# Decoder stack with windowed pooling, attention variants, gated feed-forward and routed experts

A Trainium2 kernel in Tile, and a series of changes to it. Each change is traced through the code, then its result is given.

The kernel runs 256 tokens of width 1024 through `block1`, which holds attention with pooling, a gated feed-forward and a gated embedding, and then through `nsa`, `mla` and the expert layers of `moe`. Most weights arrive by DMA into the nine-slot `ring` pool, and `mm3` forms most large products from three matmuls over `F32R` high and low parts. PSUM holds two tags, `acc` and `mm`, of four one-bank slots each. Without a tag, `ps()` returns `mm`, or alternates between the two while `self.both` is true. Dependencies between tiles, and the release of a slot before its next tile is written, order the engines; no semaphore is written by hand.

## The inputs

The reference program's inputs, by name, type and shape:

~~~text
x: float32 [1, 256, 1024]
p: float32 [1, 1, 256, 256]
rel_bias: float32 [32, 8]
g_mix_pre: float32 [1, 1024]
g_mix_post: float32 [1, 1024]
g_ffn_pre: float32 [1, 1024]
g_ffn_post: float32 [1, 1024]
w_in: float32 [1, 1024, 2048]
w_pool: float32 [1, 4, 128, 128]
pool_scale: float32 [1, 512]
w_out: float32 [1, 1024, 1024]
w_up: float32 [1, 1024, 5632]
conv_w: float32 [1, 3, 2816]
conv_b: float32 [1, 2816]
w_down: float32 [1, 2816, 1024]
w_ple: float32 [1, 256, 1024]
w_ple_gate: float32 [1, 1024, 1024]
mem_2: float32 [1, 256, 1024]
positions_2: int32 [1, 256]
nsa_w_in_2: float32 [1, 1024, 2596]
nsa_cmp_pe_2: float32 [1, 2, 32, 64]
nsa_cmp_w1_2: float32 [1, 2, 2048, 128]
nsa_cmp_w2_2: float32 [1, 2, 128, 64]
mla_w_in_2: float32 [1, 1024, 672]
mla_q_norm_2: float32 [1, 256]
mla_w_uq_2: float32 [1, 256, 1152]
mla_kv_norm_2: float32 [1, 128]
mla_w_ukv_2: float32 [1, 128, 1536]
conv_w_in_2: float32 [0, 1024, 1792]
conv_b_in_2: float32 [0, 1536]
conv_dw_w_2: float32 [0, 31, 768]
conv_dw_b_2: float32 [0, 768]
conv_ln_g_2: float32 [0, 768]
conv_ln_b_2: float32 [0, 768]
mem_w_kv_2: float32 [2, 1024, 512]
w_out_2: float32 [2, 1024, 1024]
ln_g_2: float32 [2, 2, 1024]
ln_b_2: float32 [2, 2, 1024]
moe_w_grp_2: float32 [2, 1024, 4]
moe_b_grp_2: float32 [2, 4]
moe_w_exp_2: float32 [2, 1024, 16]
moe_b_exp_2: float32 [2, 16]
moe_w_gate_2: float32 [2, 16, 1024, 512]
moe_w_up_2: float32 [2, 16, 1024, 512]
moe_w_down_2: float32 [2, 16, 512, 1024]
~~~

## The kernel

This version passes the check below. Parts that the changes do not touch are left out, as marked.

~~~python
import math
from contextlib import ExitStack
import numpy as np
import concourse.bass as bass
import concourse.tile as tile
from concourse import mybir
from concourse.bass import ds
F32 = mybir.dt.float32
F32R = mybir.dt.float32r
BF = mybir.dt.bfloat16
I32 = mybir.dt.int32
AF = mybir.ActivationFunctionType
OP = mybir.AluOpType
AX = mybir.AxisListType
S = 256
D = 1024
NEG = -1.0e30
ALPHA = 4.0 ** 0.25
RING = 9
CAP = 64
def _columns(parts):
    at, c = {}, 0
    for name, a in parts:
        at[name] = (c, c + a.shape[1])
        c += a.shape[1]
    return at, np.ascontiguousarray(np.concatenate([a for _, a in parts], 1).astype(np.float32))
def _rel_bucket(n):
    n = np.maximum(n, 0)
    nf = np.maximum(n, 1).astype(np.float32)
    large = 16 + (np.log(nf / np.float32(16)) / np.float32(math.log(8.0)) * np.float32(16)).astype(np.int32)
    return np.where(n < 16, n, np.minimum(large, 31))
# ... lines 32 to 73 left out
CAT, CBLOB, BUCKETS = _constants()
def _cols(v, k):
    return np.ascontiguousarray(v.reshape(k, 128).T)
def _layout(i):
# ... lines 78 to 80 left out
    for l in range(2):
        rb[:20, l] = np.concatenate([f("moe_b_grp_2")[l], f("moe_b_exp_2")[l]])
        w = np.concatenate([f("moe_w_grp_2")[l], f("moe_w_exp_2")[l]], 1)
        rw.append(w.reshape(8, 128, 20).transpose(1, 0, 2).reshape(128, 160))
    pe = f("nsa_cmp_pe_2")[0].reshape(2, 16, 128).transpose(2, 0, 1).reshape(128, 32)
    at, vecs = _columns([
# ... lines 87 to 91 left out
    a = {
        "cblob": CBLOB, "buckets": BUCKETS, "vecs": vecs,
        "x": f("x")[0], "xT": f("x")[0].T, "pT": f("p")[0, 0].T, "memT": f("mem_2")[0].T,
        "positions": f("positions_2").astype(np.int32), "rel_bias": f("rel_bias"),
        "rows": np.concatenate([f("g_mix_post"), f("g_ffn_post"), f("ln_g_2").reshape(4, D), f("ln_b_2").reshape(4, D)], 0),
        "w_in": f("w_in")[0], "w_pool": f("w_pool")[0], "w_out": f("w_out")[0], "w_up": f("w_up")[0],
# ... lines 98 to 104 left out
ROW = {"g_mix_post": 0, "g_ffn_post": 1}
class K:
    def __init__(self, es, tc, A, vat, dbg):
        self.es, self.tc, self.nc, self.A, self.vat, self.dbg = es, tc, tc.nc, A, vat, dbg
        self.ring = es.enter_context(tc.tile_pool(name="ring", bufs=RING))
        self.keep = es.enter_context(tc.tile_pool(name="keep", bufs=1))
        self.PS = es.enter_context(tc.tile_pool(name="ps", bufs=4, space=bass.MemoryType.PSUM))
        self.dram = es.enter_context(tc.tile_pool(name="dram", bufs=1, space=bass.MemoryType.DRAM))
        self.small = es.enter_context(tc.tile_pool(name="small", bufs=8))
        self.ptb = 2
        self.nps = 0
        self.both = True
    def show(self, name, ap):
        if name in self.dbg:
            self.nc.sync.dma_start(self.dbg[name], ap)
    def ps(self, tag=None):
        if tag is None:
            self.nps += 1
            tag = "acc" if self.both and self.nps % 2 else "mm"
        return self.PS.tile([128, 512], F32, name="ps_" + tag, tag=tag)
    def load(self, src, shape):
        t = self.ring.tile(shape, F32, name="ring", tag="ring")
        self.nc.sync.dma_start(t, src)
        return t
    def chunk(self, w, r0, nr, c0, ncol):
        return self.load(w[r0:r0 + nr, c0:c0 + ncol].rearrange("(k p) f -> p k f", p=128), [128, nr // 128, ncol])
    def c(self, name):
        a, b = CAT[name]
        return self.cst[:, a:b]
    def v(self, name, i=None, n=1):
        a, b = self.vat[name]
        return self.vecs[:, a:b] if i is None else self.vecs[:, a + i:a + i + n]
    def split(self, src, view=None, n=1024):
        nc = self.nc
        hi = self.ws.tile([128, n], F32R, name="whi", tag="whi")
        lo = self.ws.tile([128, n], F32R, name="wlo", tag="wlo")
# ... lines 141 to 144 left out
    def mm3(self, out, lhs, rhs, start, stop):
        mm = self.nc.tensor.matmul
        mm(out, lhs[0], rhs[0], start=start, stop=False)
        mm(out, lhs[0], rhs[1], start=False, stop=False)
        mm(out, lhs[1], rhs[0], start=False, stop=stop)
    def rsqrt(self, v, n):
        nc = self.nc
        i = self.small.tile([128, n], I32, name="rs_i")
        t = self.small.tile([128, n], F32, name="rs_t")
        r = self.small.tile([128, n], F32, name="rs_r")
# ... lines 155 to 167 left out
    def rms_r(self, ss, n, dim, eps):
        m = self.small.tile([128, n], F32, name="ms")
        self.nc.vector.tensor_scalar(m, ss, 1.0 / dim, eps, op0=OP.mult, op1=OP.add)
        return self.rsqrt(m, n)
    def transposed(self, src, evac):
        for k2 in range(4):
            p = self.ps()
            for j in range(2):
                for t in range(2):
                    k = 2 * k2 + j
                    self.nc.tensor.transpose(p[:, j * 256 + t * 128:j * 256 + t * 128 + 128],
                                             src[:, t, k * 128:(k + 1) * 128], self.ident)
            for j in range(2):
                evac(2 * k2 + j, p[:, j * 256:(j + 1) * 256])
    def row_bcast(self, pool, row, name):
        t = pool.tile([128, D], F32, name=name)
        r = self.A["rows"][row:row + 1, :]
        self.nc.gpsimd.dma_start(t, bass.AP(tensor=r.tensor, offset=r.offset, ap=[[0, 128], [1, D]]))
        return t
    def setup(self):
        nc, A, keep = self.nc, self.A, self.keep
        self.cst = keep.tile([128, CBLOB.shape[1]], F32, name="cst")
        self.vecs = keep.tile([128, A["vecs"].shape[1]], F32, name="vecs")
        nc.gpsimd.dma_start(self.vecs, A["vecs"])
        nc.gpsimd.dma_start(self.cst, A["cblob"])
        self.ident = self.c("ident")
        self.ones = keep.tile([128, 128], F32, name="ones")
        nc.vector.memset(self.ones, 1.0)
        self.identb = keep.tile([128, 128], BF, name="identb")
        nc.vector.tensor_copy(self.identb, self.ident)
        self.causalb = keep.tile([128, 128], BF, name="causalb")
        nc.vector.tensor_copy(self.causalb, self.c("causal"))
        self.act = self.es.enter_context(self.tc.tile_pool(name="act", bufs=1))
        self.xres = self.es.enter_context(self.tc.tile_pool(name="xres", bufs=1))
    def act_tile(self):
        t = self.act.tile([128, 2, 8, S], F32R, name="actT", tag="actT")
        return t[:, 0], t[:, 1]
    def softmax_pair(self, sc, nk, coef=None, bias=None, scale=1.0):
        nc = self.nc
        P = self.aw.tile([128, 2, 256], F32, name="prob", tag="prob", bufs=4)
        nm = self.small.tile([128, 2], F32, name="nm")
        sm = self.small.tile([128, 2], F32, name="sm")
        if bias is not None:
            nc.vector.scalar_tensor_tensor(P[:, :, :nk], sc, scale, bias, op0=OP.mult, op1=OP.add)
            nc.vector.tensor_reduce(nm, P[:, :, :nk], axis=AX.X, op=OP.max, negate=True)
            src, s = P[:, :, :nk], 1.0
        else:
            nc.vector.tensor_reduce(nm, sc, axis=AX.X, op=OP.max, negate=True)
            nc.vector.tensor_scalar(nm, nm, scale, None, op0=OP.mult)
            src, s = sc, scale
        for i in range(2):
            nc.scalar.activation(P[:, i, :nk], src[:, i], AF.Exp, bias=nm[:, i:i + 1], scale=s,
                                 accum_out=sm[:, i:i + 1])
        nc.vector.reciprocal(sm, sm)
        if coef is not None:
            nc.vector.tensor_mul(sm, sm, coef)
        for i in range(2):
            nc.vector.tensor_scalar(P[:, i, :nk], P[:, i, :nk], sm[:, i:i + 1], None, op0=OP.mult)
        return P
    def prob_t(self, P, nkt, PT, slot):
        nc = self.nc
        p = self.ps()
        for i in range(2):
            for kt in range(nkt):
                c = (i * nkt + kt) * 128
                nc.tensor.transpose(p[:, c:c + 128], P[:, i, kt * 128:(kt + 1) * 128], self.ident)
        pv = p[:, :2 * nkt * 128].rearrange("p (i k q) -> p i k q", i=2, k=nkt)
        if nkt == 1:
            nc.vector.tensor_copy(PT[:, :, slot(0)], pv[:, :, 0])
        elif slot(1) - slot(0) == 1:
            nc.scalar.copy(PT[:, :, slot(0):slot(0) + 2], pv)
        else:
            nc.scalar.copy(PT[:, :, slot(0)], pv[:, :, 0])
            nc.vector.tensor_copy(PT[:, :, slot(1)], pv[:, :, 1])
    def mixT_out(self, p, j, dst):
        self.nc.scalar.copy(dst[0][:, j], p[:, :S])
        self.nc.vector.tensor_sub(dst[1][:, j], p[:, :S], dst[0][:, j])
    def block1(self):
        nc, A, tc = self.nc, self.A, self.tc
        es = ExitStack()
        self.ws = es.enter_context(tc.tile_pool(name="ws", bufs=2))
        x = self.xres.tile([128, 2, D], F32, name="x", tag="x")
        mx = ExitStack()
        pm = mx.enter_context(tc.tile_pool(name="mixer", bufs=1))
        pt = mx.enter_context(tc.tile_pool(name="mixtmp", bufs=2))
        self.aw = pt
        xT = pm.tile([128, 8, S], F32, name="xT", tag="xT")
        nc.sync.dma_start(xT, A["xT"].rearrange("(k p) t -> p k t", p=128))
        h = self.act_tile()
        relb = pm.tile([33, 8], F32, name="relb")
        nc.vector.memset(relb, 1.0)
        nc.gpsimd.dma_start(relb[:32], A["rel_bias"])
        bk = pm.tile([33, 384], F32, name="bk")
        nc.gpsimd.dma_start(bk, A["buckets"])
        pb = self.ps()
        nc.tensor.matmul(pb[:8, :384], relb, bk, start=True, stop=True)
        tab = pm.tile([8, 384], F32, name="tab")
        nc.vector.tensor_copy(tab, pb[:8, :384])
        scr = self.dram.tile([8, 384], F32, name="scr")
        nc.gpsimd.dma_start(scr, tab)
        skew = self.dram.tile([128, 8, 384], F32, name="skew")
        nc.gpsimd.dma_start(skew, bass.AP(tensor=scr.tensor, offset=scr.offset, ap=[[0, 128], [384, 8], [1, 384]]))
        bias = pm.tile([128, 8, S], F32, name="bias")
        nc.gpsimd.dma_start(bias, bass.AP(tensor=skew.tensor, offset=skew.offset + 127, ap=[[8 * 384 - 1, 128], [384, 8], [1, S]]))
        sq = pm.tile([128, 8, S], F32, name="sq", tag="kz")
        pr = self.ps()
        for k in range(8):
            g = self.v("g_mix_pre", k)
            nc.scalar.activation(h[0][:, k], xT[:, k], AF.Copy, scale=g)
            nc.vector.scalar_tensor_tensor(h[1][:, k], xT[:, k], g, h[0][:, k], op0=OP.mult, op1=OP.subtract)
            nc.vector.tensor_mul(sq[:, k], xT[:, k], xT[:, k])
            nc.tensor.matmul(pr[:, :S], self.ones, sq[:, k], start=(k == 0), stop=(k == 7))
        R = pm.tile([128, S], F32, name="R")
        r_tok = pm.tile([128, 2], F32, name="r_tok")
# ... lines 282 to 285 left out
        for t in range(2):
            nc.tensor.transpose(pr2[:, t * 128:(t + 1) * 128], R[:, t * 128:(t + 1) * 128], self.ident)
            nc.vector.tensor_copy(r_tok[:, t:t + 1], pr2[:, t * 128:t * 128 + 1])
        def proj(c0, evac):
            for c in range(2):
                w = self.chunk(A["w_in"], 0, D, c0 + 256 * c, 256)
                for j in range(2):
                    wv = self.split(w[:, :, j * 128:(j + 1) * 128], lambda a: a.rearrange("p (k f) -> p k f", k=8))
                    p = self.ps()
                    for k in range(8):
                        self.mm3(p[:, :S], (wv[0][:, k], wv[1][:, k]), (h[0][:, k], h[1][:, k]), k == 0, k == 7)
                    evac(2 * c + j, p[:, :S])
        q = pm.tile([128, 4, S], F32, name="q")
        kz = pm.tile([128, 8, S], F32, name="kz", tag="kz")
        nc.gpsimd.memset(kz, 0.0)
        v = pm.tile([128, 2, 512], F32, name="v")
        proj(512, lambda j, p: nc.vector.tensor_mul(q[:, j], p, R))
        def k_evac(j, p):
            for s in range(2):
                r = slice(64 * s, 64 * s + 64)
                nc.vector.tensor_mul(kz[r, 2 * j + s], p[r], R[r])
        proj(1024, k_evac)
        pv = [self.ps() for _ in range(2)]
        for c in range(2):
            w = self.chunk(A["w_in"], 512 * c, 512, 1536, 512)
            for kk in range(2):
                wv = self.split(w[:, 2 * kk:2 * kk + 2], lambda a: a.rearrange("p (k f) -> p k f", k=2))
                for j in range(2):
                    k = 4 * c + 2 * kk + j
# ... lines 315 to 319 left out
        outs = []
        self.both = False
        for j in range(4):
            PT = pt.tile([128, 2, 3, 128], F32, name="PT", tag="PT", bufs=self.ptb)
            for qt in range(2):
                nk = 128 * (qt + 1)
                s = self.ps()
                sv = s.rearrange("p (i k) -> p i k", i=2)[:, :, :nk]
                nc.tensor.matmul(sv, q[:, j, qt * 128:qt * 128 + 128], kz[:, 2 * j:2 * j + 2, :nk], start=True, stop=True)
                P = self.softmax_pair(sv, nk, bias=bias[:, 2 * j:2 * j + 2, (128 - 128 * qt):], scale=0.125)
                self.prob_t(P, qt + 1, PT, (lambda kt: 0) if qt == 0 else (lambda kt: 1 + kt))
            o = self.ps("acc")
            self.pv(o, PT, [v[:, :, (2 * j + s) * 64:(2 * j + s) * 64 + 64] for s in range(2)])
            outs.append(o)
        u = pm.tile([128, 4, S], F32, name="u")
        proj(0, lambda j, p: nc.vector.tensor_mul(u[:, j], p, R))
        self.show("u", u)
        mixT = self.act_tile()
        for j in range(4):
            self.mixT_out(outs[j], 4 + j, mixT)
        self.both = True
        wp = pm.tile([128, 4, 128], F32, name="wp")
        nc.gpsimd.dma_start(wp, A["w_pool"].rearrange("g c d -> c g d"))
        for g in range(4):
            w_ = 2 << g
            cur, width = u[:, g], 1
            while width < w_:
                nxt = pt.tile([128, S], F32, name="win", tag="win")
# ... lines 348 to 352 left out
            pl = pt.tile([128, S], F32, name="pl", tag="pl")
            nc.vector.scalar_tensor_tensor(pl, cur, 1.0 / w_, u[:, g], op0=OP.mult, op1=OP.subtract)
            pp = self.ps()
            nc.tensor.matmul(pp[:, :S], wp[:, g], pl, start=True, stop=True)
            sc = self.v("pool_scale", g)
            nc.scalar.activation(mixT[0][:, g], pp[:, :S], AF.Copy, scale=sc)
            nc.vector.scalar_tensor_tensor(mixT[1][:, g], pp[:, :S], sc, mixT[0][:, g], op0=OP.mult, op1=OP.subtract)
        self.show("mixT", mixT[0].bitcast(F32))
        nc.gpsimd.dma_start(x, A["x"].rearrange("(t p) d -> p t d", p=128))
        gpost = self.row_bcast(pm, 0, "gpost")
        Y = self.out_proj(A["w_out"], mixT)
        self.rms_residual(pt, x, Y, gpost)
        self.show("x1", x)
        mx.close()
        fx = ExitStack()
        pf = fx.enter_context(tc.tile_pool(name="ffn", bufs=1))
        pg = fx.enter_context(tc.tile_pool(name="ffntmp", bufs=2))
        xn = pf.tile([128, 2, D], F32, name="xn")
        for t in range(2):
            ss = self.small.tile([128, 1], F32, name="ss")
            nc.scalar.activation(xn[:, t], x[:, t], AF.Square, accum_out=ss)
            r = self.rms_r(ss, 1, D, 1e-6)
            nc.vector.tensor_scalar(xn[:, t], x[:, t], r, None, op0=OP.mult)
        h = self.act_tile()
        def evac(k, p):
            g = self.v("g_ffn_pre", k)
            nc.scalar.activation(h[0][:, k], p, AF.Copy, scale=g)
            nc.vector.scalar_tensor_tensor(h[1][:, k], p, g, h[0][:, k], op0=OP.mult, op1=OP.subtract)
        self.transposed(xn, evac)
        gpost = self.row_bcast(pf, 1, "gpost")
        self.both = False
        Y = [[self.ps("acc") for _ in range(2)] for _ in range(2)]
        for c in range(11):
            wg = self.chunk(A["w_up"], 0, D, 256 * c, 256)
            wu = self.chunk(A["w_up"], 0, D, 2816 + 256 * c, 256)
            ah = pg.tile([128, 2, S], F32R, name="ah")
            al = pg.tile([128, 2, S], F32R, name="al")
            for j in range(2):
                ft = 2 * c + j
                pgv = []
                for w in (wg, wu):
                    wv = self.split(w[:, :, j * 128:(j + 1) * 128], lambda a: a.rearrange("p (k f) -> p k f", k=8))
                    p = self.ps()
                    for k in range(8):
                        self.mm3(p[:, :S], (wv[0][:, k], wv[1][:, k]), (h[0][:, k], h[1][:, k]), k == 0, k == 7)
                    pgv.append(p)
                pgt, pvl = pgv
                cv = pg.tile([128, S], F32, name="cv")
                nc.scalar.activation(cv, pgt[:, :S], AF.Identity, scale=self.v("conv_w", 44 + ft), bias=self.v("conv_b", ft))
                nc.vector.scalar_tensor_tensor(cv[:, 1:], pgt[:, :S - 1], self.v("conv_w", 22 + ft), cv[:, 1:], op0=OP.mult, op1=OP.add)
                nc.vector.scalar_tensor_tensor(cv[:, 2:], pgt[:, :S - 2], self.v("conv_w", ft), cv[:, 2:], op0=OP.mult, op1=OP.add)
                ge = pg.tile([128, S], F32, name="ge")
# ... lines 405 to 417 left out
        self.both = True
        self.rms_residual(pg, x, Y, gpost)
        self.show("x2", x)
        fx.close()
        self.rope_tables()
        ex = ExitStack()
        pe = ex.enter_context(tc.tile_pool(name="ple", bufs=1))
        pTr = pe.tile([128, 2, S], F32, name="pTr")
        nc.gpsimd.dma_start(pTr, A["pT"].rearrange("(k p) t -> p k t", p=128))
        ph = pe.tile([128, 2, S], F32R, name="ph")
        pl = pe.tile([128, 2, S], F32R, name="pl")
        nc.scalar.copy(ph, pTr)
        nc.vector.tensor_sub(pl, pTr, ph)
        pw = pe.tile([128, 2, D], F32, name="pw")
        wple = self.chunk(A["w_ple"], 0, 256, 0, D)
        PW = [[self.ps() for _ in range(2)] for _ in range(2)]
# ... lines 434 to 440 left out
        for t in range(2):
            for n in range(2):
                nc.scalar.copy(pw[:, t, n * 512:(n + 1) * 512], PW[t][n])
        h = self.act_tile()
        def evac2(k, p):
            nc.scalar.copy(h[0][:, k], p)
            nc.vector.tensor_sub(h[1][:, k], p, h[0][:, k])
        self.transposed(x, evac2)
        Z = self.out_proj(A["w_ple_gate"], h)
        for t in range(2):
            for n in range(2):
                ns = slice(n * 512, n * 512 + 512)
                sg = pe.tile([128, 512], F32, name="sg", bufs=2)
# ... lines 454 to 460 left out
    def pv(self, o, PT, vs):
        mm = self.nc.tensor.matmul
        for s in range(2):
            mm(o[64 * s:64 * s + 64, :S], vs[s][:, 0], PT[:, s, 0:2], start=True, stop=False)
        for s in range(2):
            mm(o[64 * s:64 * s + 64, 128:S], vs[s][:, 1], PT[:, s, 2], start=False, stop=True)
    def out_proj(self, w, hT):
        Y = [[self.ps("acc") for _ in range(2)] for _ in range(2)]
# ... lines 469 to 479 left out
    def rms_residual(self, pool, x, Y, g):
        nc = self.nc
        for t in range(2):
            sq = pool.tile([128, 512], F32, name="rr_sq", tag="rr")
            ss = self.small.tile([128, 2], F32, name="ss2")
            for n in range(2):
                nc.scalar.activation(sq, Y[t][n], AF.Square, accum_out=ss[:, n:n + 1])
            s1 = self.small.tile([128, 1], F32, name="ss1")
            nc.vector.tensor_add(s1, ss[:, 0:1], ss[:, 1:2])
            r = self.rms_r(s1, 1, D, 1e-6)
            for n in range(2):
                ns = slice(n * 512, n * 512 + 512)
                tmp = pool.tile([128, 512], F32, name="rr_t", tag="rr")
                nc.vector.scalar_tensor_tensor(tmp, Y[t][n], r, g[:, ns], op0=OP.mult, op1=OP.mult)
                nc.vector.tensor_add(x[:, t, ns], x[:, t, ns], tmp)
    def rope_tables(self):
        nc, A, keep = self.nc, self.A, self.keep
        self.Cn = keep.tile([128, S], F32, name="Cn")
        self.Sn = keep.tile([128, S], F32, name="Sn")
        self.Tk = keep.tile([128, S], F32, name="Tk")
        self.Tq = keep.tile([128, S], F32, name="Tq")
        with self.tc.tile_pool(name="rope", bufs=1) as pr:
            pi = pr.tile([128, S], I32, name="pi")
            p = A["positions"]
            nc.gpsimd.dma_start(pi, bass.AP(tensor=p.tensor, offset=p.offset, ap=[[0, 128], [1, S]]))
            pf = pr.tile([128, S], F32, name="pf")
            nc.vector.tensor_copy(pf, pi)
            half_pi = pr.tile([128, 1], F32, name="half_pi")
            nc.vector.memset(half_pi, math.pi / 2)
            def sincos(inv):
                a = pr.tile([128, S], F32, name="ang")
                b = pr.tile([128, S], F32, name="absr")
                ki = pr.tile([128, S], I32, name="ki")
                kf = pr.tile([128, S], F32, name="kf")
                nc.vector.tensor_scalar(a, pf, inv, None, op0=OP.mult)
                nc.vector.tensor_scalar(kf, a, 1.0 / (2 * math.pi), None, op0=OP.mult)
                nc.vector.tensor_copy(ki, kf)
                nc.vector.tensor_copy(kf, ki)
                hi = 6.28125
                mid = float(np.float32(round((2 * math.pi - hi) * 2 ** 22) / 2 ** 22))
                for part in (hi, mid, 2 * math.pi - hi - mid):
                    nc.vector.scalar_tensor_tensor(a, kf, -part, a, op0=OP.mult, op1=OP.add)
                for lim, op in ((math.pi, OP.is_gt), (-math.pi, OP.is_lt)):
                    nc.vector.tensor_scalar(b, a, lim, None, op0=op)
                    nc.vector.scalar_tensor_tensor(a, b, -2 * math.pi if lim > 0 else 2 * math.pi, a, op0=OP.mult, op1=OP.add)
                lim = float(np.nextafter(np.float32(math.pi), np.float32(0)))
                nc.vector.tensor_scalar(a, a, lim, -lim, op0=OP.min, op1=OP.max)
                nc.vector.scalar_tensor_tensor(b, a, -1.0, a, op0=OP.mult, op1=OP.max)
                sn = pr.tile([128, S], F32, name="sn")
                cs = pr.tile([128, S], F32, name="cs")
                nc.scalar.activation(sn, a, AF.Sin)
                nc.scalar.activation(cs, b, AF.Sin, scale=-1.0, bias=half_pi)
                return cs, sn
            cs, sn = sincos(self.c("inv_n"))
            rot = self.c("rot_n")
            nrot = pr.tile([128, 1], F32, name="nrot")
            nc.vector.tensor_scalar(nrot, rot, -1.0, 1.0, op0=OP.mult, op1=OP.add)
            nc.vector.tensor_scalar(self.Cn, cs, rot, nrot, op0=OP.mult, op1=OP.add)
            nc.vector.tensor_scalar(self.Sn, sn, self.c("sgn_n"), None, op0=OP.mult)
            cs, sn = sincos(self.c("inv_m"))
            nc.vector.tensor_copy(self.Tk[0:64], cs[0:64])
            nc.vector.tensor_scalar(self.Tk[64:128], sn[64:128], self.c("sgn_m")[64:128], None, op0=OP.mult)
            nc.vector.memset(self.Tq[0:64], 1.0)
            nc.vector.tensor_copy(self.Tq[64:96], self.Tk[0:32])
            nc.vector.tensor_copy(self.Tq[96:128], self.Tk[96:128])
# ... lines 545 to 566 left out
    def mem_kv(self, l, pool):
        nc, A = self.nc, self.A
        mkz = pool.tile([128, 4, S], F32, name="mkz")
        mv = pool.tile([128, 2, 256], F32, name="mv")
        nc.gpsimd.memset(mkz, 0.0)
        with self.tc.tile_pool(name=f"mem{l}", bufs=1) as pm:
            mh = pm.tile([128, 8, S], F32R, name="mh")
            ml = pm.tile([128, 8, S], F32R, name="ml")
# ... lines 575 to 578 left out
            def evac(j, p):
                for s in range(2):
                    r = slice(64 * s, 64 * s + 64)
                    nc.scalar.copy(mkz[r, 2 * j + s], p[r])
# ... lines 583 to 585 left out
    def cross(self, xq, mixT):
        nc = self.nc
        mkz, mv = self.mem
        for j in range(2):
            PT = self.aw.tile([128, 2, 2, S], F32, name="PTx", tag="PT", bufs=self.ptb)
            for qt in range(2):
# ... lines 592 to 594 left out
                P = self.softmax_pair(sv, 256, scale=0.125)
# ... lines 596 to 609 left out
    def nsa(self, x):
        nc, A, tc = self.nc, self.A, self.tc
        es = ExitStack()
        self.ws = es.enter_context(tc.tile_pool(name="ws_n", bufs=2))
        self.mem_kv(0, es.enter_context(tc.tile_pool(name="mkv_n", bufs=1)))
        pn = es.enter_context(tc.tile_pool(name="nsa", bufs=1))
        pt = es.enter_context(tc.tile_pool(name="nsat", bufs=2))
        self.aw = pt
        h = self.act_tile()
        def evac(k, p):
            nc.scalar.copy(h[0][:, k], p)
            nc.vector.tensor_sub(h[1][:, k], p, h[0][:, k])
        self.transposed(x, evac)
        W = A["nsa_w_in"]
        def rope(p, outs, C, Sg, n):
            xs = pt.tile([128, S], F32, name="rp_x")
# ... lines 626 to 628 left out
            t2 = pt.tile([128, S], F32, name="rp_t")
# ... lines 630 to 635 left out
        kall = pn.tile([128, 4, 2, S], F32, name="kall")
        nc.gpsimd.memset(kall, 0.0)
        for br, c0 in ((0, 768 + 512), (1, 768 + 1024)):
            def k_evac(j, p, br=br):
                rope(p, [(kall[halves[s], 2 * j + s, br], halves[s]) for s in range(2)], self.Cn, self.Sn, S)
            self.fproj(W, c0, 256, h, k_evac)
        q = pn.tile([128, 6, S], F32, name="q")
# ... lines 643 to 653 left out
        vs = pn.tile([128, 2, 2, 256], F32, name="vs")
        self.tproj256(W, 768 + 768, h, vs[:, 0])
        self.tproj256(W, 768 + 1280, h, vs[:, 1])
        wg = pn.tile([128, 8, 36], F32, name="wg")
# ... lines 658 to 662 left out
        gT = pn.tile([36, S], F32, name="gT")
        nc.scalar.activation(gT, p[:36, :S], AF.Sigmoid)
        gates = pn.tile([128, 2, 12, 3], F32, name="gates")
# ... lines 666 to 671 left out
        for i, c0 in ((0, 768), (1, 1024)):
            kc = pn.tile([128, 2, S], F32, name="kc", tag="kc", bufs=2)
            self.fproj(W, c0, 256, h, lambda j, p, kc=kc: nc.scalar.copy(kc[:, j], p))
            kp = pn.tile([128, 4, 128], F32, name="kp", tag="kp", bufs=2)
# ... lines 676 to 679 left out
            bt = pn.tile([128, 16, 64], F32, name="blk", tag="blk", bufs=2)
# ... lines 681 to 690 left out
        hid = pn.tile([128, 128], F32, name="hid")
# ... lines 692 to 694 left out
        hidT = pn.tile([128, 128], F32, name="hidT")
        nc.vector.tensor_copy(hidT, p[:, :128])
        w2 = self.v("w2")
        w2k = pn.tile([128, 128], F32, name="w2k")
# ... lines 699 to 702 left out
        kcz = pn.tile([128, 4, 16], F32, name="kcz")
        nc.vector.memset(kcz, 0.0)
        ends = lambda T: T[:, 31:S:16].unsqueeze(1).to_broadcast([128, 4, 15])
        kcr = pn.tile([128, 60], F32, name="kcr")
        rope_c = pn.tile([128, 2, 60], F32, name="rope_c")
# ... lines 708 to 713 left out
        vb = pn.tile([128, 2, 6, 64], F32, name="vb")
        for c in range(2):
            hv = pn.tile([128, 6, 16], F32, name="hv", tag="hv", bufs=2)
# ... lines 717 to 724 left out
        xq = pn.tile([128, 2, S], F32, name="xq")
        self.fproj(W, 2340, 256, h, lambda j, p: nc.scalar.copy(xq[:, j], p))
        PcT = pn.tile([96, 2, S], F32, name="PcT")
        for qt in range(2):
# ... lines 729 to 733 left out
            sc = pt.tile([128, 12, 16], F32, name="sc")
            m01 = self.c("cmp01")[:, qt * 16:qt * 16 + 16].unsqueeze(1).to_broadcast([128, 12, 16])
            neg = self.c("cmpneg")[:, qt * 16:qt * 16 + 16].unsqueeze(1).to_broadcast([128, 12, 16])
            mx = self.small.tile([128, 12], F32, name="cmx")
            sm = self.small.tile([128, 12], F32, name="csm")
# ... lines 739 to 752 left out
            nc.scalar.copy(PcT[:, :, qt * 128:(qt + 1) * 128], p[:96, :256].rearrange("p (c q) -> p c q", c=2))
        mixT = self.act_tile()
        for j in range(6):
            o = self.ps("acc")
            PTs = []
            for s in range(2):
# ... lines 759 to 762 left out
                PT = pt.tile([128, 2, 3, 128], F32, name="PT", tag="PT", bufs=self.ptb)
                PTs.append(PT)
                for qt in range(2):
                    nk = 128 * (qt + 1)
                    sp = self.ps("mm")
                    sv = sp.rearrange("p (i k) -> p i k", i=2)[:, :, :nk]
                    nc.tensor.matmul(sv, qi[:, qt * 128:qt * 128 + 128], kall[:, kv, :, :nk], start=True, stop=False)
                    for i in range(2):
                        nc.tensor.matmul(sv[:, i, nk - 128:], self.identb, self.causalb, start=False, stop=(i == 1))
                    P = self.softmax_pair(sv, nk, coef=gates[:, qt, hd, 1:3], scale=0.125)
                    self.prob_t(P, qt + 1, PT, (lambda kt: 0) if qt == 0 else (lambda kt: 1 + kt))
            mm = nc.tensor.matmul
            for s in range(2):
                hd = 2 * j + s
                c, r = divmod(hd, 6)
                mm(o[64 * s:64 * s + 64, :S], vb[:96, c, r], PcT[:, c], start=True, stop=False)
            for i in range(2):
                for s in range(2):
                    kv = (2 * j + s) // 3
                    mm(o[64 * s:64 * s + 64, :S], vs[:, i, 0, kv * 64:kv * 64 + 64], PTs[s][:, i, 0:2], start=False, stop=False)
                for s in range(2):
                    kv = (2 * j + s) // 3
                    mm(o[64 * s:64 * s + 64, 128:S], vs[:, i, 1, kv * 64:kv * 64 + 64], PTs[s][:, i, 2], start=False, stop=(i == 1))
            self.mixT_out(o, j, mixT)
        self.cross(xq, mixT)
        self.show("mix0", mixT[0].bitcast(F32))
        self.residual_ln(pt, x, self.out_proj(A["w_out2"][0], mixT))
        es.close()
    def mla(self, x):
        nc, A, tc = self.nc, self.A, self.tc
        es = ExitStack()
        self.ws = es.enter_context(tc.tile_pool(name="ws_m", bufs=2))
        self.mem_kv(1, es.enter_context(tc.tile_pool(name="mkv_m", bufs=1)))
        pn = es.enter_context(tc.tile_pool(name="mla", bufs=1))
        pt = es.enter_context(tc.tile_pool(name="mlat", bufs=2))
        self.aw = pt
        h = self.act_tile()
        xf = pt.tile([128, S], F32, name="xf")
        def evac(k, p):
            i = (0 * 2 + 1) * 8 + k
            xf = pt.tile([128, S], F32, name="xf")
            nc.vector.tensor_scalar(xf, p, self.v("ln_g", i), self.v("ln_b", i), op0=OP.mult, op1=OP.add)
            nc.scalar.copy(h[0][:, k], xf)
            nc.vector.tensor_sub(h[1][:, k], xf, h[0][:, k])
# ... lines 807 to 811 left out
        W = A["mla_w_in"]
        cT = pn.tile([128, 3, S], F32R, name="cT")
        cL = pn.tile([128, 3, S], F32R, name="cL")
        sq = pn.tile([128, 3, S], F32, name="sqm")
        def lat(i, p, gain):
            nc.scalar.activation(sq[:, i], p, AF.Square)
            nc.scalar.activation(cT[:, i], p, AF.Copy, scale=gain)
            nc.vector.scalar_tensor_tensor(cL[:, i], p, gain, cT[:, i], op0=OP.mult, op1=OP.subtract)
# ... lines 820 to 822 left out
        for r in range(2):
            wv = self.split(wkv[r][:, :, :128], lambda a: a.rearrange("p (k f) -> p k f", k=4), n=512)
            hi = self.ws.tile([128, 4, 2, 2, 32], F32R, name="whi", tag="whi")
            lo = self.ws.tile([128, 4, 2, 2, 32], F32R, name="wlo", tag="wlo")
# ... lines 827 to 841 left out
        kall = pn.tile([128, 12, S], F32, name="kall")
        t1 = pt.tile([128, S], F32, name="kr_t")
        t2 = pt.tile([128, S], F32, name="kr_u")
# ... lines 845 to 848 left out
        xq = pn.tile([128, 2, S], F32, name="xq")
        self.fproj(W, 416, 256, h, lambda j, p: nc.scalar.copy(xq[:, j], p))
        R = []
        for tiles, dim in (((0, 1), 256), ((2,), 128)):
# ... lines 853 to 855 left out
            r = pn.tile([128, S], F32, name="Rm", tag=f"Rm{dim}")
# ... lines 857 to 860 left out
        r_kv = pn.tile([128, 2], F32, name="r_kv")
# ... lines 862 to 865 left out
        TR = pn.tile([128, S], F32, name="TR")
        nc.vector.tensor_mul(TR, self.Tq, R[0])
        wu = self.load(A["mla_w_ukv"], [128, 1536]).rearrange("p (h a f) -> p a h f", h=12, a=2)
        v = pn.tile([128, 2, 12, 64], F32, name="v")
# ... lines 870 to 888 left out
        q = pn.tile([128, 12, S], F32, name="q")
        for hb in range(3):
            wq = self.load(A["mla_w_uq"][:, 384 * hb:384 * hb + 384].rearrange("(k p) f -> p k f", p=128), [128, 2, 384])
            src = wq.rearrange("p k (h f) -> p k h f", h=4)
            hi = self.ws.tile([128, 2, 4, 128], F32R, name="whi", tag="whi")
            lo = self.ws.tile([128, 2, 4, 128], F32R, name="wlo", tag="wlo")
# ... lines 895 to 905 left out
        for j in range(6):
            PT = pt.tile([128, 2, 3, 128], F32, name="PT", tag="PT", bufs=self.ptb)
            for qt in range(2):
# ... lines 909 to 914 left out
                P = self.softmax_pair(sv, nk, scale=scale)
# ... lines 916 to 923 left out
    def residual_ln(self, pool, x, Y):
        nc = self.nc
        for t in range(2):
            st = self.small.tile([128, 2, 6], F32, name="ln_st")
            mv = self.small.tile([128, 2], F32, name="ln_mv")
            for n in range(2):
                ns = slice(n * 512, n * 512 + 512)
                nc.vector.scalar_tensor_tensor(x[:, t, ns], x[:, t, ns], ALPHA, Y[t][n], op0=OP.mult, op1=OP.add)
                nc.vector.bn_stats(st[:, n], x[:, t, ns])
            nc.vector.bn_aggr(mv, st)
            ve = self.small.tile([128, 1], F32, name="ln_ve")
            nc.vector.tensor_scalar(ve, mv[:, 1:2], 1e-5, None, op0=OP.add)
            r = self.rsqrt(ve, 1)
            nc.vector.tensor_scalar(x[:, t], x[:, t], mv[:, 0:1], r, op0=OP.subtract, op1=OP.mult)
    def moe(self, l, x):
        nc, A, tc = self.nc, self.A, self.tc
        es = ExitStack()
        pn = es.enter_context(tc.tile_pool(name=f"moe{l}", bufs=1))
        pt = es.enter_context(tc.tile_pool(name=f"moet{l}", bufs=2))
# ... lines 943 to 945 left out
        xT = pn.tile([128, 8, S], F32, name="xT")
# ... lines 947 to 951 left out
        lT = pn.tile([20, S], F32, name="lT")
# ... lines 953 to 957 left out
        lg = pn.tile([128, 2, 4], F32, name="lg")
        le = pn.tile([128, 8, 4], F32, name="le")
        nc.vector.tensor_copy(lg, pv[:, :, 0:4])
        nc.vector.tensor_copy(le.rearrange("p (t g) e -> p t g e", t=2), pv[:, :, 4:20].rearrange("p t (g e) -> p t g e", g=4))
        xh = pn.tile([128, 2, D], F32R, name="xh")
        xl = pn.tile([128, 2, D], F32R, name="xl")
# ... lines 964 to 967 left out
        def rank(src, n, name):
            gt = pn.tile([128, n, 4, 4], F32, name=name + "_gt")
            eq = pn.tile([128, n, 4, 4], F32, name=name + "_eq")
            r = pn.tile([128, n, 4], F32, name=name + "_r")
# ... lines 972 to 982 left out
        m2 = pn.tile([128, 10], F32, name="m2")
        nc.vector.tensor_reduce(m2[:, 0:2], lg, axis=AX.X, op=OP.max)
        nc.vector.tensor_reduce(m2[:, 2:10], le, axis=AX.X, op=OP.max)
        ex = pn.tile([128, 10, 4], F32, name="ex")
# ... lines 987 to 989 left out
        gsel = pn.tile([128, 8], F32, name="gsel")
        nc.vector.tensor_scalar(gsel, rg.rearrange("p t g -> p (t g)"), 0.5, None, op0=OP.is_lt)
        sel = pn.tile([128, 8, 4], F32, name="sel")
        nc.vector.scalar_tensor_tensor(sel, re, 1.5, bc(gsel, 8), op0=OP.is_lt, op1=OP.mult)
        selb = pn.tile([128, 2, 16], BF, name="selb")
        nc.vector.tensor_copy(selb, sel.rearrange("p (t g) e -> p t (g e)", t=2))
        p = self.ps()
        befb = pn.tile([128, 128], BF, name="befb")
        onesb = pn.tile([128, 128], BF, name="onesb")
# ... lines 999 to 1005 left out
        pos = pn.tile([128, 2, 16], F32, name="pos")
# ... lines 1007 to 1009 left out
        cnt = pn.tile([128, 1], F32, name="cnt")
        nc.vector.tensor_reduce(cnt, p[:, 32:48], axis=AX.X, op=OP.max)
        over = pn.tile([128, 1], I32, name="over")
        nc.vector.tensor_scalar(over, cnt, float(CAP), None, op0=OP.is_gt)
        w = pn.tile([128, 2, 16], F32, name="w")
        nc.vector.tensor_mul(w, ex[:, 2:10].rearrange("p (t g) e -> p t (g e)", t=2), self_)
        s2 = pn.tile([128, 2, 2], F32, name="s2")
# ... lines 1017 to 1020 left out
        gate = pn.tile([128, 2, 16], F32, name="gate")
        nc.vector.tensor_mul(gate, w, s2[:, 0].unsqueeze(2).to_broadcast([128, 2, 16]))
        ghl = pn.tile([128, 2, 16, 2], F32R, name="ghl")
        nc.scalar.copy(ghl[:, :, :, 0], gate)
        nc.vector.tensor_sub(ghl[:, :, :, 1], gate, ghl[:, :, :, 0])
        self.show(f"gate{l}", gate)
        slots = self.c("slots").unsqueeze(1).to_broadcast([128, 2, CAP])
        def places(pr):
            Sp = pt.tile([128, 2, 128], F32R, name="Sp", bufs=3)
            for t in range(2):
                nc.vector.tensor_tensor(Sp[:, t].rearrange("p (e c) -> p e c", e=2), slots,
                                        pos[:, t, 2 * pr:2 * pr + 2].unsqueeze(2).to_broadcast([128, 2, CAP]), op=OP.is_equal)
            return Sp
        self.both = False
        F = [[self.ps("acc") for _ in range(2)] for _ in range(2)]
        for pr in range(8):
            Sp = places(pr)
            xg = pt.tile([128, 8, 128], F32, name="xg")
            for d4 in range(2):
                p = self.ps()
                for dd in range(4):
                    dsl = slice((4 * d4 + dd) * 128, (4 * d4 + dd) * 128 + 128)
                    o = p[:, dd * 128:dd * 128 + 128]
                    for t in range(2):
                        nc.tensor.matmul(o, xh[:, t, dsl], Sp[:, t], start=(t == 0), stop=False)
                        nc.tensor.matmul(o, xl[:, t, dsl], Sp[:, t], start=False, stop=(t == 1))
                for dd in range(4):
                    k = 4 * d4 + dd
                    nc.scalar.activation(xg[:, k], p[:, dd * 128:dd * 128 + 128], AF.Identity, scale=lng(k), bias=lnb(k))
            p = self.ps()
            for t in range(2):
# ... lines 1052 to 1055 left out
            ST = pt.tile([128, S], F32R, name="ST")
            nc.vector.tensor_copy(ST, p[:, :S])
            gw = self.small.tile([128, 1], F32, name="gw")
# ... lines 1059 to 1073 left out
            hd = pt.tile([128, 512], F32, name="hd")
# ... lines 1075 to 1079 left out
            hT = pt.tile([128, 4, 128], F32, name="hT")
# ... lines 1081 to 1091 left out
            yh = pt.tile([128, 2, 512], F32R, name="yh", bufs=1)
            yl = pt.tile([128, 2, 512], F32R, name="yl", bufs=1)
# ... lines 1094 to 1096 left out
            for t in range(2):
                for n in range(2):
                    st = ST[:, t * 128:t * 128 + 128]
                    nc.tensor.matmul(F[t][n], st, yh[:, n], start=(pr == 0), stop=False)
                    nc.tensor.matmul(F[t][n], st, yl[:, n], start=False, stop=(pr == 7))
            if pr == 0:
                g, b = self.row_bcast(pn, 2 + 2 * l, "lg"), self.row_bcast(pn, 6 + 2 * l, "lb")
                for t in range(2):
                    nc.gpsimd.tensor_mul(x[:, t], x[:, t], g)
                    nc.gpsimd.tensor_add(x[:, t], x[:, t], b)
            if pr == 1:
                self.overflow(l, pn, pt, x, xT, gate, pos, over)
        self.both = True
        self.residual_ln(pt, x, F)
        es.close()
    def overflow(self, l, pn, pt, x, xT, gate, pos, over):
        nc, A, tc = self.nc, self.A, self.tc
        og = pn.tile([128, 16, 2], F32, name="og")
        nc.vector.scalar_tensor_tensor(og.rearrange("p e t -> p t e"), pos, CAP - 0.5, gate, op0=OP.is_gt, op1=OP.mult)
        rv = nc.values_load(over[0:1, 0:1], min_val=0, max_val=1)
        with tc.If(rv > 0):
            with tc.For_i(0, 16) as e:
                oge = pn.tile([128, 2], F32, name="oge")
                nc.vector.tensor_copy(oge, og[:, ds(e, 1)].rearrange("p e t -> p (e t)"))
                hd = pt.tile([128, 8, 128], F32, name="xg")
                hdv = hd.rearrange("p k c -> p (k c)").rearrange("p (t f) -> p t f", t=2)
                ps = {}
                for w in ("moe_w_gate", "moe_w_up"):
                    for t in range(2):
                        ps[w, t] = self.ps()
                for w in ("moe_w_gate", "moe_w_up"):
                    for k in range(8):
                        wt = pt.tile([128, 512], F32, name="hd")
                        nc.sync.dma_start(wt, A[w][l].rearrange("e d f -> (e d) f")[ds(e * D + k * 128, 128), :])
                        for t in range(2):
                            nc.tensor.matmul(ps[w, t], xT[:, k, t * 128:t * 128 + 128], wt, start=(k == 0), stop=(k == 7))
                for t in range(2):
                    nc.scalar.activation(hdv[:, t], ps["moe_w_gate", t], AF.Silu)
                    nc.vector.scalar_tensor_tensor(hdv[:, t], hdv[:, t], oge[:, t:t + 1], ps["moe_w_up", t], op0=OP.mult, op1=OP.mult)
                hT = pt.tile([128, 8, 128], F32, name="xg")
                for t in range(2):
                    p = self.ps()
                    for k in range(4):
                        nc.tensor.transpose(p[:, k * 128:k * 128 + 128], hdv[:, t, k * 128:k * 128 + 128], self.ident)
                    nc.vector.tensor_copy(hT[:, 4 * t:4 * t + 4], p.rearrange("p (k c) -> p k c", k=4))
                ps = [[self.ps() for _ in range(2)] for _ in range(2)]
                for k in range(4):
                    for n in range(2):
                        wt = pt.tile([128, 512], F32, name="hd")
                        nc.sync.dma_start(wt, A["moe_w_down"][l].rearrange("e f d -> (e f) d")[ds(e * 512 + k * 128, 128), n * 512:n * 512 + 512])
                        for t in range(2):
                            nc.tensor.matmul(ps[t][n], hT[:, 4 * t + k], wt, start=(k == 0), stop=(k == 3))
                for t in range(2):
                    for n in range(2):
                        ns = slice(n * 512, n * 512 + 512)
                        nc.vector.scalar_tensor_tensor(x[:, t, ns], ps[t][n], 1.0 / ALPHA, x[:, t, ns], op0=OP.mult, op1=OP.add)
    def finish(self, x, out):
        nc = self.nc
        with self.tc.tile_pool(name="fin", bufs=1) as pn:
            g, b = self.row_bcast(pn, 2 + 3, "lg"), self.row_bcast(pn, 6 + 3, "lb")
            for t in range(2):
                nc.vector.tensor_mul(x[:, t], x[:, t], g)
                nc.vector.tensor_add(x[:, t], x[:, t], b)
                nc.sync.dma_start(out[t * 128:t * 128 + 128], x[:, t])
def body(tc, A, out, vat, dbg=None, stage=9):
    def stop(x):
        tc.nc.sync.dma_start(out.rearrange("(t p) d -> p t d", p=128), x)
    with ExitStack() as es:
        k = K(es, tc, A, vat, dbg or {})
        k.setup()
        x = k.block1()
# ... lines 1168 to 1180 left out
def kernel(**inputs):
    import concourse.bacc as _bacc
    from concourse.bass_utils import run_bass_kernel_spmd as _run
    nc = _bacc.Bacc("TRN2", target_bir_lowering=False, num_devices=1)
    lay, vat = _layout(inputs)
    arrays = {f"in_{k}_dram": v for k, v in lay.items()}
    A = {k: nc.dram_tensor(f"in_{k}_dram", v.shape, mybir.dt.from_np(v.dtype), kind="ExternalInput").ap()
         for k, v in lay.items()}
    out = nc.dram_tensor("out_0_dram", (S, D), F32, kind="ExternalOutput").ap()
# ... lines 1190 to 1194 left out
~~~

## The check

Each version is built for the chip and then run in the instruction-level simulator with its race detector on. The run must end, and the outputs must be finite and agree with the reference within bounds. A version can fail by a data race (a PSUM bank conflict among them), a semaphore race, a deadlock, NaN or inf, wrong values, a read of memory that it has not written, or a refusal by the build. The simulator fills memory that was never written with NaN and refuses most reads of bytes that still belong to an earlier tile. Tile gives a tile its slot at its first write; tiles of one tag take their slots in the order in which the code first writes them, while other ready work may be reordered; a deadlock over slots is found when the kernel is built.

## Change 1, to the kernel above

~~~diff
--- before.py
+++ after.py
@@ -110,9 +110,9 @@
         self.keep = es.enter_context(tc.tile_pool(name="keep", bufs=1))
         self.PS = es.enter_context(tc.tile_pool(name="ps", bufs=4, space=bass.MemoryType.PSUM))
         self.dram = es.enter_context(tc.tile_pool(name="dram", bufs=1, space=bass.MemoryType.DRAM))
-        self.small = es.enter_context(tc.tile_pool(name="small", bufs=8))
+        self.small = es.enter_context(tc.tile_pool(name="small", bufs=3))
+        self.nps = 0
         self.ptb = 2
-        self.nps = 0
         self.both = True
     def show(self, name, ap):
         if name in self.dbg:
@@ -275,7 +275,7 @@
             g = self.v("g_mix_pre", k)
             nc.scalar.activation(h[0][:, k], xT[:, k], AF.Copy, scale=g)
             nc.vector.scalar_tensor_tensor(h[1][:, k], xT[:, k], g, h[0][:, k], op0=OP.mult, op1=OP.subtract)
-            nc.vector.tensor_mul(sq[:, k], xT[:, k], xT[:, k])
+            nc.gpsimd.tensor_mul(sq[:, k], xT[:, k], xT[:, k])
             nc.tensor.matmul(pr[:, :S], self.ones, sq[:, k], start=(k == 0), stop=(k == 7))
         R = pm.tile([128, S], F32, name="R")
         r_tok = pm.tile([128, 2], F32, name="r_tok")
@@ -296,9 +296,10 @@
                         self.mm3(p[:, :S], (wv[0][:, k], wv[1][:, k]), (h[0][:, k], h[1][:, k]), k == 0, k == 7)
                     evac(2 * c + j, p[:, :S])
         q = pm.tile([128, 4, S], F32, name="q")
-        kz = pm.tile([128, 8, S], F32, name="kz", tag="kz")
+        kz = pm.tile([128, 8, S], F32, name="kz")
         nc.gpsimd.memset(kz, 0.0)
         v = pm.tile([128, 2, 512], F32, name="v")
+        u = pm.tile([128, 4, S], F32, name="u")
         proj(512, lambda j, p: nc.vector.tensor_mul(q[:, j], p, R))
         def k_evac(j, p):
             for s in range(2):
@@ -317,8 +318,24 @@
                         self.mm3(pv[t], (h[0][:, k, ts_], h[1][:, k, ts_]), (wv[0][:, j], wv[1][:, j]), k == 0, k == 7)
         for t in range(2):
             nc.scalar.activation(v[:, t], pv[t], AF.Copy, scale=r_tok[:, t:t + 1])
-        outs = []
-        self.both = False
+        proj(0, lambda j, p: nc.vector.tensor_mul(u[:, j], p, R))
+        self.show("u", u)
+        relb = pm.tile([33, 8], F32, name="relb")
+        nc.vector.memset(relb, 1.0)
+        nc.gpsimd.dma_start(relb[:32], A["rel_bias"])
+        bk = pm.tile([33, 384], F32, name="bk")
+        nc.gpsimd.dma_start(bk, A["buckets"])
+        pb = self.ps()
+        nc.tensor.matmul(pb[:8, :384], relb, bk, start=True, stop=True)
+        tab = pm.tile([8, 384], F32, name="tab")
+        nc.vector.tensor_copy(tab, pb[:8, :384])
+        scr = self.dram.tile([8, 384], F32, name="scr")
+        nc.sync.dma_start(scr, tab)
+        skew = self.dram.tile([128, 8, 384], F32, name="skew")
+        nc.sync.dma_start(skew, bass.AP(tensor=scr.tensor, offset=scr.offset, ap=[[0, 128], [384, 8], [1, 384]]))
+        bias = pm.tile([128, 8, S], F32, name="bias", tag="bias")
+        nc.sync.dma_start(bias, bass.AP(tensor=skew.tensor, offset=skew.offset + 127, ap=[[8 * 384 - 1, 128], [384, 8], [1, S]]))
+        mixT = self.act_tile()
         for j in range(4):
             PT = pt.tile([128, 2, 3, 128], F32, name="PT", tag="PT", bufs=self.ptb)
             for qt in range(2):
@@ -328,16 +345,9 @@
                 nc.tensor.matmul(sv, q[:, j, qt * 128:qt * 128 + 128], kz[:, 2 * j:2 * j + 2, :nk], start=True, stop=True)
                 P = self.softmax_pair(sv, nk, bias=bias[:, 2 * j:2 * j + 2, (128 - 128 * qt):], scale=0.125)
                 self.prob_t(P, qt + 1, PT, (lambda kt: 0) if qt == 0 else (lambda kt: 1 + kt))
-            o = self.ps("acc")
+            o = self.ps()
             self.pv(o, PT, [v[:, :, (2 * j + s) * 64:(2 * j + s) * 64 + 64] for s in range(2)])
-            outs.append(o)
-        u = pm.tile([128, 4, S], F32, name="u")
-        proj(0, lambda j, p: nc.vector.tensor_mul(u[:, j], p, R))
-        self.show("u", u)
-        mixT = self.act_tile()
-        for j in range(4):
-            self.mixT_out(outs[j], 4 + j, mixT)
-        self.both = True
+            self.mixT_out(o, 4 + j, mixT)
         wp = pm.tile([128, 4, 128], F32, name="wp")
         nc.gpsimd.dma_start(wp, A["w_pool"].rearrange("g c d -> c g d"))
         for g in range(4):
@@ -419,7 +429,6 @@
         self.rms_residual(pg, x, Y, gpost)
         self.show("x2", x)
         fx.close()
-        self.rope_tables()
         ex = ExitStack()
         pe = ex.enter_context(tc.tile_pool(name="ple", bufs=1))
         pTr = pe.tile([128, 2, S], F32, name="pTr")
@@ -1123,7 +1132,7 @@
                 ps = {}
                 for w in ("moe_w_gate", "moe_w_up"):
                     for t in range(2):
-                        ps[w, t] = self.ps()
+                        ps[w, t] = self.ps("mm")
                 for w in ("moe_w_gate", "moe_w_up"):
                     for k in range(8):
                         wt = pt.tile([128, 512], F32, name="hd")
@@ -1135,11 +1144,11 @@
                     nc.vector.scalar_tensor_tensor(hdv[:, t], hdv[:, t], oge[:, t:t + 1], ps["moe_w_up", t], op0=OP.mult, op1=OP.mult)
                 hT = pt.tile([128, 8, 128], F32, name="xg")
                 for t in range(2):
-                    p = self.ps()
+                    p = self.ps("mm")
                     for k in range(4):
                         nc.tensor.transpose(p[:, k * 128:k * 128 + 128], hdv[:, t, k * 128:k * 128 + 128], self.ident)
                     nc.vector.tensor_copy(hT[:, 4 * t:4 * t + 4], p.rearrange("p (k c) -> p k c", k=4))
-                ps = [[self.ps() for _ in range(2)] for _ in range(2)]
+                ps = [[self.ps("mm") for _ in range(2)] for _ in range(2)]
                 for k in range(4):
                     for n in range(2):
                         wt = pt.tile([128, 512], F32, name="hd")
@@ -1164,6 +1173,7 @@
     with ExitStack() as es:
         k = K(es, tc, A, vat, dbg or {})
         k.setup()
+        k.rope_tables()
         x = k.block1()
         if stage == 1:
             return stop(x)
~~~

The change builds the relative-bias tables a second time after the projections, moves `proj(0)` ahead of attention, evacuates each `o` inside the loop, runs `rope_tables` first, and cuts `small` to three buffers. Two things are to be checked: whether `h` has had its last read before `mixT` takes the `actT` slot, and whether the second `bias` gets its slot and the second `scr`, `skew` and `bias` hold complete data when read.

`mixT = self.act_tile()` takes tag `actT`, whose one slot `h` holds. `h` is read by `proj(512)`, `proj(1024)` and `proj(0)`, each 2 × 2 × 8 × 3 = 96 matmuls, and by `self.mm3(pv[t], ...)`. After the diff all of them stand above the attention loop. `mixT` is first written by `self.mixT_out(o, 4 + j, mixT)` at `j` 0, so it waits only for earlier work, none of which needs `mixT`.

`bias` has one slot. The first `scr` is last read by the DMA into the first `skew`, that one by the DMA into the first `bias`, and no line reads the first `bias`. Every release therefore depends on earlier work alone.

The Trainium skill's DMA page requires a DMA that reads an earlier one's bytes to wait for its completion semaphore. The dependencies through `scr` and `skew` supply those waits. In row p the last DMA reads columns 127 - p to 382 - p, inside the 384 written, so `bias` is complete when `softmax_pair` reads it.

Verdict: it passes the check.

Result: the version passed the check.

## Change 2, to the kernel above

~~~diff
--- before.py
+++ after.py
@@ -380,8 +380,7 @@
             nc.vector.scalar_tensor_tensor(h[1][:, k], p, g, h[0][:, k], op0=OP.mult, op1=OP.subtract)
         self.transposed(xn, evac)
         gpost = self.row_bcast(pf, 1, "gpost")
-        self.both = False
-        Y = [[self.ps("acc") for _ in range(2)] for _ in range(2)]
+        Y = [[self.ps() for _ in range(2)] for _ in range(2)]
         for c in range(11):
             wg = self.chunk(A["w_up"], 0, D, 256 * c, 256)
             wu = self.chunk(A["w_up"], 0, D, 2816 + 256 * c, 256)
@@ -415,7 +414,6 @@
                         ns = slice(n * 512, n * 512 + 512)
                         self.mm3(Y[t][n], (ah[:, j, ts_], al[:, j, ts_]), (wv[0][:, ns], wv[1][:, ns]),
                                  c + j == 0, c == 10 and j == 1)
-        self.both = True
         self.rms_residual(pg, x, Y, gpost)
         self.show("x2", x)
         fx.close()
~~~

The change draws the four feed-forward accumulators `Y` from `self.ps()` and leaves `self.both` true through the loop over `c`. Two things are to be checked: whether the `acc` and `mm` slots not held by `Y` suffice for the tiles that each `j` keeps live, and whether each `Y[t][n]` keeps its bank and partial sums from its first `mm3` until `rms_residual` has read it.

Four successive `self.ps()` calls make `Y` while `self.both` is true, so two tiles fall to `acc` and two to `mm`, whatever the parity of `self.nps`. Two slots of each tag remain. Each `j` pass calls `self.ps()` once for `wg` and once for `wu`, one tile per tag, and `pgv` is built anew in each pass. A pass thus occupies three of four slots in each tag, and the fourth lets the next pass begin.

A `Y[t][n]` is 512 fp32, which is one whole bank. Over 11 × 2 passes it receives 66 matmuls; `c + j == 0` gives a start flag to the first alone. The Trainium skill's PSUM page says that such a flag clears written-bits only in the bank it writes, so the starts of the `p` tiles, in other banks, leave the sums of `Y` alone.

`rms_residual` reads each `Y[t][n]` by `AF.Square` and again by `scalar_tensor_tensor`. The slot stays held until that second read, so all 66 contributions are seen.

Verdict: it passes the check.

Result: the version passed the check.

## Change 3, to the kernel above

~~~diff
--- before.py
+++ after.py
@@ -110,9 +110,9 @@
         self.keep = es.enter_context(tc.tile_pool(name="keep", bufs=1))
         self.PS = es.enter_context(tc.tile_pool(name="ps", bufs=4, space=bass.MemoryType.PSUM))
         self.dram = es.enter_context(tc.tile_pool(name="dram", bufs=1, space=bass.MemoryType.DRAM))
-        self.small = es.enter_context(tc.tile_pool(name="small", bufs=8))
+        self.small = es.enter_context(tc.tile_pool(name="small", bufs=3))
+        self.nps = 0
         self.ptb = 2
-        self.nps = 0
         self.both = True
     def show(self, name, ap):
         if name in self.dbg:
@@ -204,7 +204,7 @@
         return t[:, 0], t[:, 1]
     def softmax_pair(self, sc, nk, coef=None, bias=None, scale=1.0):
         nc = self.nc
-        P = self.aw.tile([128, 2, 256], F32, name="prob", tag="prob", bufs=4)
+        P = self.aw.tile([128, 2, 256], F32, name="prob", tag="prob")
         nm = self.small.tile([128, 2], F32, name="nm")
         sm = self.small.tile([128, 2], F32, name="sm")
         if bias is not None:
~~~

The change lowers the `small` pool from eight buffers to three and lets the `prob` tag take its pool's default of two instead of four. Two things are to be checked: whether no tag of `small`, such as `nm`, `sm` or `rs_r`, needs more than three tiles live at once, and whether each `P` is read to the end before the second following `softmax_pair` writes the same slot.

`softmax_pair` takes one `nm` and one `sm` per call. The second `nc.scalar.activation` is the last reader of `nm`, and the closing `tensor_scalar` is the last reader of `sm`, both inside the same call. A fourth call therefore reuses slots whose readers stand three calls earlier. `rsqrt` takes one `rs_i`, `rs_t` and `rs_r`; in the printed callers the returned `r` is read in the same `t` pass, by the `tensor_scalar` that scales `x` into `xn`, by the two products of `rms_residual` or by the last `tensor_scalar` of `residual_ln`. No printed caller collects tiles of `small`, so three slots per tag serve.

In `block1` there are 4 × 2 = 8 calls, each with one `P`. `self.prob_t(P, ...)` follows at once, and its two or four transposes are the last reads. The third `P` waits for the first one's transposes. These need an `mm` tile, freed by the copies into `PT`; the four `outs` sit in `acc` and do not compete. The 24 calls in `nsa` have the same pairing of one `P` and one `prob_t`, so no wait points forward. In `cross` and `mla` each `j` makes two `P`, one per `qt`, which two slots hold.

Verdict: it passes the check.

Result: the version passed the check.

## Change 4, on top of change 2

~~~diff
--- before.py
+++ after.py
@@ -380,7 +380,8 @@
             nc.vector.scalar_tensor_tensor(h[1][:, k], p, g, h[0][:, k], op0=OP.mult, op1=OP.subtract)
         self.transposed(xn, evac)
         gpost = self.row_bcast(pf, 1, "gpost")
-        Y = [[self.ps() for _ in range(2)] for _ in range(2)]
+        self.both = False
+        Y = [[self.ps("acc") for _ in range(2)] for _ in range(2)]
         for c in range(11):
             wg = self.chunk(A["w_up"], 0, D, 256 * c, 256)
             wu = self.chunk(A["w_up"], 0, D, 2816 + 256 * c, 256)
@@ -414,6 +415,7 @@
                         ns = slice(n * 512, n * 512 + 512)
                         self.mm3(Y[t][n], (ah[:, j, ts_], al[:, j, ts_]), (wv[0][:, ns], wv[1][:, ns]),
                                  c + j == 0, c == 10 and j == 1)
+        self.both = True
         self.rms_residual(pg, x, Y, gpost)
         self.show("x2", x)
         fx.close()
@@ -762,7 +764,7 @@
                 PTs.append(PT)
                 for qt in range(2):
                     nk = 128 * (qt + 1)
-                    sp = self.ps("mm")
+                    sp = self.ps()
                     sv = sp.rearrange("p (i k) -> p i k", i=2)[:, :, :nk]
                     nc.tensor.matmul(sv, qi[:, qt * 128:qt * 128 + 128], kall[:, kv, :, :nk], start=True, stop=False)
                     for i in range(2):
@@ -1029,8 +1031,7 @@
                 nc.vector.tensor_tensor(Sp[:, t].rearrange("p (e c) -> p e c", e=2), slots,
                                         pos[:, t, 2 * pr:2 * pr + 2].unsqueeze(2).to_broadcast([128, 2, CAP]), op=OP.is_equal)
             return Sp
-        self.both = False
-        F = [[self.ps("acc") for _ in range(2)] for _ in range(2)]
+        F = [[self.ps() for _ in range(2)] for _ in range(2)]
         for pr in range(8):
             Sp = places(pr)
             xg = pt.tile([128, 8, 128], F32, name="xg")
@@ -1104,7 +1105,6 @@
                     nc.gpsimd.tensor_add(x[:, t], x[:, t], b)
             if pr == 1:
                 self.overflow(l, pn, pt, x, xT, gate, pos, over)
-        self.both = True
         self.residual_ln(pt, x, F)
         es.close()
     def overflow(self, l, pn, pt, x, xT, gate, pos, over):
~~~

The change restores the `acc` accumulators in the feed-forward block, draws `sp` in `nsa` from `self.ps()`, and takes `F` in `moe` from `self.ps()` with `self.both` left true. Two things are to be checked: whether `o` finds an `acc` slot beside the `sp` and `prob_t` tiles that share the tag, and whether the slots `F` leaves in each tag suffice for the tiles of `moe` and `overflow`.

In `nsa` each `j` makes four passes over `s` and `qt`. A pass calls `self.ps()` for `sp` and again in `prob_t`, one tile per tag. `o` takes its slot at its first matmul, which the code puts after the readers of those tiles, and `mixT_out` frees it in the same `j`. Four `acc` slots serve.

In `moe`, `self.both` is now true, so `F` takes two `acc` and two `mm` slots, written from `pr` 0 on. `overflow` follows at `pr` 1. Its body draws 4 + 2 + 4 = 10 tiles, five per tag. `with tc.If(rv > 0):` is scheduled as one unit and starts only with its body's slots free; two in `acc` are too few.

`F` is read only in `residual_ln`, by the statement that also reads `x`, which the block writes. So `F` waits for the block, and the block for the slots of `F`. Later passes cannot go ahead, since their PSUM tiles come after the block's in each tag. The three `Sp` slots fill with passes 2, 3 and 4, and everything stands.

Verdict: it deadlocks.

Result: the version deadlocked.

~~~text
DeadlockException: Deadlock detected!
Tile Sp_6476 (needed by I-6477, InstTensorTensor from kernel.py::1031) is waiting for a slot of tag 'Sp' (without tag= or offset=, a tile's tag is its name) of pool 'moet0' (bufs=3); all of that tag's slots are held by Sp_6008, Sp_6164, Sp_6320.
Tile ps_acc_5883 (needed by I-5867, BassTileConditionalBlock from kernel.py::1115) is waiting for a slot of tag 'acc' of pool 'ps' (bufs=4); only 2 of that tag's slots are held (by ps_acc_5527, ps_acc_5529), but this control-flow block can't start until as many are free as its body uses.
[cut]
~~~
